# A change to a kernel

A Trainium2 kernel in raw Bass. Each change is traced through the code before it is run; then its result is given, and at the end why.

## The inputs

From the reference program:

~~~python
D_MODEL = 1024
BATCH = 1
SEQ = 1024
DEPTH = 1
DEC_BATCH = 8
DEC_SEQ = 8
PAST_LEN = 4096
PAGE_SIZE = 128
ATTN_HEADS = 4
QK_DIM = 64
V_DIM = 2 * QK_DIM
ATTN_WIDTH = ATTN_HEADS * V_DIM
QK_COLS = ATTN_HEADS * 2 * QK_DIM
ROT_DIM = QK_DIM // 4
ROPE_THETA = 500000.0
Q_BLOCK = 128
RG_WIDTH = D_MODEL - ATTN_WIDTH
RG_BLOCKS = 8
RG_BLOCK_W = RG_WIDTH // RG_BLOCKS
RG_C = 8.0
CONV_WIDTH = 4
MIX_WIDTH = ATTN_WIDTH + RG_WIDTH
IN_WIDTH = 2 * QK_COLS + ATTN_WIDTH + 2 * RG_WIDTH
PEER_HEADS = 8
PEER_KEYS = 128
PEER_EXPERTS = PEER_KEYS * PEER_KEYS
PEER_TOPK = 16
PEER_QHALF = 128
PEER_BLOCK = 128
PLE_DIM = 256
LN_EPS = 1e-5
DEEPNORM_ALPHA = (2.0 * DEPTH) ** 0.25
DEEPNORM_BETA = (8.0 * DEPTH) ** -0.25
kernel_name = 'hybrid_diffattn_rglru_peer_step'
~~~

The reference program's inputs, by name, type and shape:

~~~text
x_prompt: float32 [1, 1024, 1024]
x_sample: float32 [8, 8, 1024]
p_prompt: float32 [1, 1, 1024, 256]
p_sample: float32 [1, 8, 8, 256]
cache_k: float32 [1, 320, 128, 4, 128]
cache_v: float32 [1, 320, 128, 4, 128]
state_h: float32 [1, 8, 512]
state_conv: float32 [1, 8, 3, 512]
page_table: int32 [8, 32]
w_in: float32 [1, 1024, 2560]
lambda_q1: float32 [1, 64]
lambda_k1: float32 [1, 64]
lambda_q2: float32 [1, 64]
lambda_k2: float32 [1, 64]
subln_g: float32 [1, 128]
conv_w: float32 [1, 4, 512]
conv_b: float32 [1, 512]
rg_wa: float32 [1, 8, 64, 64]
rg_ba: float32 [1, 512]
rg_wx: float32 [1, 8, 64, 64]
rg_bx: float32 [1, 512]
rg_lambda: float32 [1, 512]
w_out: float32 [1, 1024, 1024]
ln1_g: float32 [1, 1024]
ln1_b: float32 [1, 1024]
peer_wq: float32 [1, 1024, 2048]
peer_keys: float32 [1, 8, 2, 128, 128]
peer_u: float32 [1, 16384, 1024]
peer_v: float32 [1, 16384, 1024]
ln2_g: float32 [1, 1024]
ln2_b: float32 [1, 1024]
ple_w: float32 [1, 256, 1024]
ple_gate_w: float32 [1, 1024, 1024]
ple_gate_b: float32 [1, 1024]
~~~

## The kernel

This version passes the check below. Parts that the changes do not touch are left out, as marked.

~~~python
import math
from collections import namedtuple
from contextlib import ExitStack
import concourse.bass as bass
from concourse import mybir
F32 = mybir.dt.float32
I32 = mybir.dt.int32
U32 = mybir.dt.uint32
ALU = mybir.AluOpType
BF16 = mybir.dt.bfloat16
ACT = mybir.ActivationFunctionType
AX_X = mybir.AxisListType.X
P = 128
D = 1024
KC = D // P
SEQ = 1024
NT = SEQ // P
DB, DS = 8, 8
SR = DB * DS
PAST, PAGE = 4096, 128
NPG = PAST // PAGE
H, QK, VD = 4, 64, 128
AW = H * VD
RW = D - AW
RC = RW // P
# ... lines 26 to 29 left out
PH, PK, TOPK = 8, 128, 16
NGT = 4
NDT = NT - NGT
NR = 3
# ... lines 34 to 44 left out
        self.eng, self.sem, self.n = eng, sem, 0
# ... lines 46 to 54 left out
def rows(dram, start, n):
    return dram[bass.ds(start, n), :]
def head_of(a, h):
    return a["peer_wq"].rearrange("(k p) n -> p k n", p=P)[:, :, 2 * PK * h:2 * PK * (h + 1)]
def program(nc, a, o):
    top = ExitStack()
    def maker(ctx):
        def sb(name, shape, dt=F32):
            return ctx.enter_context(nc.sbuf_tensor(name, shape, dt))
        def ps(name, shape=(P, 512)):
            return ctx.enter_context(nc.psum_tensor(name, list(shape), F32))
        sems = []
        def sem(name):
            sems.append(nc.alloc_semaphore(name=name))
            return sems[-1]
        def give_back():
            if sems:
                nc.clear_and_free_semaphores(sems)
                nc.all_engine_barrier()
        ctx.callback(give_back)
        return sb, ps, sem
    with top:
        sb, _, sem = maker(top)
        ident = sb("ident", [P, P])
        nlam = sb("nlam", [P, 1])
        g_row = sb("g_row", [P, VD])
        smask = sb("smask", [P, DS])
        cbase = sb("cbase", [P, H * DS])
        hmask = sb("hmask", [P, H])
        sel = sb("sel", [P, H * DS])
        qTs = sb("qTs", [P, H, SR])
        kTs = sb("kTs", [P, H, SR])
        mixS = sb("mixS", [P, KC, SR])
        x1_d = nc.dram_tensor("x1_scratch", (SEQ + SR, D), F32, kind="Internal").ap()
        ffn_d = nc.dram_tensor("ffn_scratch", (NGT * P, D), F32, kind="Internal").ap()
# ... lines 90 to 95 stand in the diff
        s_wq = [sem(f"s_wq{n}") for n in range(NR)]
        room = wq[:].rearrange("p k n -> p (k n)")
        kT, qT, v_all, spare = [room[:, n * 4 * D:(n + 1) * 4 * D] for n in range(4)]
        x1Td = kT.rearrange("p (k t) -> p k t", k=KC)
# ... lines 100 to 102 left out
        with ExitStack() as c1:
            sb1, _, _ = maker(c1)
# ... lines 105 to 109 left out
            mixR = sb1("mixR", [P, RC, SEQ])
            with ExitStack() as c2:
                sb2, _, sem2 = maker(c2)
# ... lines 113 to 116 left out
                def load_w_in(sp):
                    sp.dma_start(xrow, rows(a["x_prompt"], 0, P)).then_inc(s_x, 16)
# ... lines 119 to 129 left out
                constants(nc, a, maker, ident, nlam, g_row, causal, smask, cbase, hmask, sel, rgp, hba, sp4, rope,
                          load_w_in)
                projection(nc, a, o, maker, ident, rgp, hba, sp4, rope, qTs, kTs, mixS, mixR, kT, qT, v_all,
                           w_in, s_w, xrow, s_x, spare, load_w_rest)
            mixA = sb1("mixA", [P, H, SEQ])
            sb1, _, sem1 = maker(c1)
            w_out, g1, b1 = sb1("w_out", [P, KC, D]), sb1("g1", [P, D]), sb1("b1", [P, D])
            s_wo = sem1("s_wo")
            zeros = sb1("zeros", [P, 2 * D])
            def load_w_out(sp):
                wv = a["w_out"].rearrange("(k p) n -> p k n", p=P)
                for k in range(KC):
                    sp.dma_start(w_out[:, k, :], wv[:, k, :]).then_inc(s_wo, 16)
                sp.dma_start(g1[:], a["ln1_g"].to_broadcast([P, D])).then_inc(s_wo, 16)
                sp.dma_start(b1[:], a["ln1_b"].to_broadcast([P, D])).then_inc(s_wo, 16)
# ... lines 145 to 153 stand in the diff
        lq = sb("lq", [P, 4, QK])
        raw = sb("raw", [8 * RC, P])
        smT = sb("smT", [DS, P])
        w = sb("w", [P, 12, RC])
        e = sb("e", [P, 4])
        bank = ps("c_bank")
        bank2 = ps("c_bank2")
# ... lines 161 to 167 left out
        with nc.Block() as block:
            @block.sync
            def _(sp):
                for n, name in enumerate(("lambda_q1", "lambda_k1", "lambda_q2", "lambda_k2")):
                    sp.dma_start(lq[:, n, :], a[name].to_broadcast([P, QK])).then_inc(s_ld, 16)
                sp.dma_start(g_row[:], a["subln_g"].to_broadcast([P, VD])).then_inc(s_ld, 16)
# ... lines 174 to 183 left out
            def _(pool):
                pool.memset(ident[:], 0.0).then_inc(s_pool, 1)
# ... lines 186 to 188 left out
                pool.affine_select(out=ident[:], in_=ident[:], compare_op=ALU.not_equal, fill=1.0, base=0,
# ... lines 190 to 195 left out
            def _(pe):
                pe.wait_ge(s_pool, 5)
                pe.wait_ge(s_ld, 160)
                pe.transpose(bank[:, 0:8 * RC], raw[:], ident[0:8 * RC, 0:8 * RC]).then_inc(s_pe, 1)
                pe.transpose(bank2[:, 0:DS], smT[:], ident[0:DS, 0:DS]).then_inc(s_pe, 1)
# ... lines 201 to 209 left out
            def _(dve):
# ... lines 211 to 216 left out
                ch.add(dve.tensor_scalar(g_row[:], g_row[:], 1.0 - LAM_INIT, None, ALU.mult))
                dve.wait_ge(s_pe, 2)
                ch.add(dve.tensor_copy(rgp[:], bank[:, 0:8 * RC]))
                ch.add(dve.tensor_copy(smask[:], bank2[:, 0:DS]))
                ch.add(dve.tensor_reduce(sel[:], ident[:].rearrange("p (n j) -> p j n", n=4), AX_X, ALU.add))
# ... lines 222 to 258 left out
def projection(nc, a, o, maker, ident, rgp, hba, sp4, rope, qTs, kTs, mixS, mixR, kT, qT, v_all,
               w_in, s_w, xrow, s_x, spare, ahead):
    with ExitStack() as ctx:
        sb, ps, sem = maker(ctx)
# ... lines 263 to 284 left out
        B = [ps(f"p_bank{n}") for n in range(8)]
        s_rg = sem("s_rg")
        s_zero = sem("s_zero")
        s_st = sem("s_st")
# ... lines 289 to 296 left out
        with nc.Block() as block:
            @block.sync
            def _(sp):
# ... lines 300 to 305 left out
                sp.dma_start(tail[:, 0, :], a["state_conv"]).then_inc(s_st, 16)
                sp.dma_start(tail[0:DB, 1, :], a["state_h"]).then_inc(s_st, 16)
                def out_tile(t, R, kd, vd, v_src, at):
                    sp.wait_ge(s["rope"], t + 1)
                    sp.dma_start(rows(kd, at, R), qk[0:R, AW:2 * AW]).then_inc(s["kout"], 16)
                    sp.wait_ge(s["vev"], t + 1)
                    sp.dma_start(rows(vd, at, R), v_src).then_inc(s["vout"], 16)
                def prompt_tile(t):
                    sp.wait_ge(s["xps"], 2 * t + 2)
                    sp.dma_start(xrow[:], rows(xrow_d[0], t * P + P, P)).then_inc(s["x"], 16)
# ... lines 316 to 341 left out
            def _(pe):
# ... lines 343 to 352 left out
                def rg_gates(t, R):
# ... lines 354 to 357 left out
                    for m, (bank, done) in enumerate(((Rb, "r"), (Ib, "i"))):
# ... lines 359 to 361 left out
                        last.then_inc(s[done], 1)
                def channel_major(t, R, bank, col, done):
# ... lines 364 to 367 left out
                    last.then_inc(s[done], 1)
                def token_major(R, bank, col, done):
# ... lines 370 to 372 left out
                    last.then_inc(s[done], 1)
                def tile(t, R, before):
# ... lines 375 to 395 left out
                    for bank, at, done in ((B[5], 0, "qTp"), (B[6], AW, "kTp")):
# ... lines 397 to 399 left out
                        last.then_inc(s[done], 1)
# ... lines 401 to 416 left out
                pe.wait_ge(s_st, 32)
# ... lines 418 to 432 left out
            def _(act):
# ... lines 434 to 438 left out
                def rg_tail(t, R, L, dec_t):
                    G = R // L
# ... lines 441 to 506 left out
            def _(dve):
# ... lines 508 to 513 left out
                def rg_tail(t, R, L, dec_t, inp_t, hb_t, y_dst):
                    G = R // L
# ... lines 516 to 543 left out
                def conv(t, R, L, xr_t, carry):
                    G = R // L
# ... lines 546 to 583 left out
                def prompt_y(t):
                    return lambda c: mixR[:, c, bass.ds(t * P, P)].rearrange("p (g l) -> p g l", g=1)
# ... lines 586 to 615 left out
                rg_tail(NT, SR, DS, decs, inps, hbs,
                        lambda c: mixS[:, RC + c, :].rearrange("p (g l) -> p g l", g=DB))
                dve.wait_ge(s["hT"], 2)
                for c in range(RC):
                    ch.add(dve.tensor_copy(cst[:, c, :].rearrange("p (g j) -> p g j", g=DB),
# ... lines 621 to 627 stand in the diff
        qz = sb("qz", [P, NQ, 2, P])
        pm = [spare[:, n * 2 * SEQ:(n + 1) * 2 * SEQ].rearrange("p (m t) -> p m t", m=2) for n in range(2)]
        squares = [sb(f"squares{n}", [P, VD]) for n in range(2)]
# ... lines 631 to 634 left out
        mx = sb("mx", [P, NT, 2])
        nb = sb("nb", [P, NT, 2])
        z = sb("z", [P, NT, 2])
# ... lines 638 to 644 stand in the diff
        XB = OB
        ln = LayerNorm(sb, sem, "ln1", g1, b1)
        s_res = [sem(f"s_m_res{n}") for n in range(2)]
        s_st = [sem(f"s_m_st{n}") for n in range(2)]
        sx = {n: sem("s_m_" + n) for n in ("mm", "sum", "x1", "ch", "xt", "xe")}
        TILES = list(range(NGT, NT)) + list(range(NGT))
# ... lines 651 to 657 left out
        def wait(eng, sm, value):
            if not isinstance(value, int) or value > 0:
                eng.wait_ge(sm, value)
# ... lines 661 to 668 left out
        with nc.Block() as block:
            @block.sync
            def _(sp):
                def load(g):
                    sp.dma_start(res[g % 2][:], rows(a["x_prompt"], TILES[g] * P, P)).then_inc(s_res[g % 2], 16)
                ahead(sp)
                sp.wait_ge(s["zero"], 2)
                for g in gate_d:
                    flat = g.rearrange("(p e) t -> p (e t)", p=P)
                    for n in range(0, PK * P, 2 * D):
# ... lines 679 to 691 stand in the diff
            def _(pool):
                def take(hd, i):
                    for m in range(2):
# ... lines 695 to 713 left out
            def _(pe):
                def scores(hd, i):
                    G = hd * NT + i
                    pe.wait_ge(s["qh"], G + 1)
                    for m in range(2):
                        wait(pe, s["exp"], 2 * G - 1 + m if not (isinstance(hd, int) and hd + i == 0) else 0)
                        for c in range(0, (i + 1) * P, 512):
                            n = min(512, (i + 1) * P - c)
                            pe.matmul(S[m][:, c:c + n], qz[:, i % NQ, m, :],
# ... lines 723 to 726 left out
                        pe.matmul(S[m][:, i * P:i * P + P], ident16[:], causal16[:], start=False,
                                  stop=True).then_inc(s["s"], 1)
                def turn(hd, k):
                    pe.wait_ge(s["w"], hd * NT + k + 1)
                    for g, js in enumerate(blocks(k)):
                        wait(pe, s["te"], hd * NG + (groups[k - 1] if k else 0))
                        for j in js:
                            last = pe.transpose(TB[g][:, (j - 4 * g) * P:(j - 4 * g) * P + P],
                                                w[k % 2][:, j * P:j * P + P], ident[:])
# ... lines 736 to 747 left out
                def heads_turn(g):
                    wait(pe, s["ote"], g - 1)
                    pe.wait_ge(s["on"], g + 1)
                    for hd in range(H):
                        last = pe.transpose(TB[g % 2][:, hd * P:hd * P + P], oh[:, hd * NT + TILES[g], :], ident[:])
                    last.then_inc(s["ot"], 1)
                def half_mix(g, h, src, k0):
                    T = TILES[g]
                    for k in range(H):
                        last = pe.matmul(B[g % 2][h], src[:, k, T * P:T * P + P],
                                         w_out[:, k0 + k, h * 512:h * 512 + 512],
                                         start=(k0 > 0 and k == 0), stop=(k0 == 0 and k == H - 1))
                    return last
                def x1_turn(g):
                    pe.wait_ge(sx["x1"], g + 1)
                    wait(pe, sx["xe"], 2 * g)
                    for h in range(2):
                        for c in range(4):
                            k = 4 * h + c
                            last = pe.transpose(XB[h][:, c * P:c * P + P], res[g % 2][:, k * P:k * P + P], ident[:])
                        last.then_inc(sx["xt"], 1)
                walk(pe, steps)
                pe.wait_ge(s_wo, 16 * (KC + 2))
                pe.wait_ge(s["exp"], 2 * H * NT)
                for h in range(2):
                    half_mix(0, h, mixR, H)
                for g in range(4):
                    heads_turn(g)
                    if g % 2:
                        half_mix(1, g // 2, mixR, H)
                for g in range(NT):
                    wait(pe, sx["sum"], g - 1)
                    if g > 1:
                        for h in range(2):
                            half_mix(g, h, mixR, H)
                    pe.wait_ge(s["ote"], g + 1)
                    for h in range(2):
                        last = half_mix(g, h, mixA, 0)
                        if h == 1:
                            last.then_inc(sx["mm"], 1)
                        if g == 0:
                            for n in range(4 + 2 * h, 6 + 2 * h):
# ... lines 790 to 795 stand in the diff
                    G = hd * NT + i
                    wait(act, s["w"], G - 1)
                    for m in range(2):
                        act.wait_ge(s["nb"], 2 * G + m + 1)
                        act.activation(pm[i % 2][:, m, 0:(i + 1) * P], S[m][:, 0:(i + 1) * P], ACT.Exp,
# ... lines 801 to 823 left out
                for g in range(NT):
                    T = TILES[g]
# ... lines 826 to 828 left out
                def x1_turned(g):
                    for h in range(2):
                        act.wait_ge(sx["xt"], 2 * g + h + 1)
                        act.activation(x1Td[:, 4 * h:4 * h + 4, g * P:g * P + P],
                                       XB[h][:].rearrange("p (c t) -> p c t", c=4), ACT.Copy).then_inc(sx["xe"], 1)
                for g in range(NT):
                    if 0 <= g - 1 < NDT:
# ... lines 836 to 838 left out
            def _(dve):
                ch = Chain(dve, s["ch"])
                def maxima(hd, i):
                    for m in range(2):
                        dve.wait_ge(s["s"], 2 * (hd * NT + i) + m + 1)
                        ch.add(dve.tensor_reduce(mx[:, i, m:m + 1], S[m][:, 0:(i + 1) * P], AX_X, ALU.max))
# ... lines 845 to 864 left out
                dve.tensor_copy(ident16[:], ident[:]).then_inc(s["m16"], 1)
# ... lines 866 to 879 left out
                for T in TILES:
                    for n in range(T, H * NT, NT):
                        last = dve.scalar_tensor_tensor(out=oh[:, n, :], in0=oh[:, n, :], scalar=ss[:, 0, n:n + 1],
                                                        in1=g_row[:], op0=ALU.mult, op1=ALU.mult)
                    last.then_inc(s["on"], 1)
                chx = Chain(dve, sx["ch"])
                dve.wait_ge(s_wo, 16 * (KC + 2))
                for g in range(NT):
                    n = g % 2
                    dve.wait_ge(s_res[n], 16 * (g // 2 + 1))
                    dve.wait_ge(sx["mm"], g + 1)
                    for h in range(2):
                        part = res[n][:, h * 512:h * 512 + 512]
# ... lines 893 to 896 left out
                    last.then_inc(sx["sum"], 1)
                    dve.wait_ge(sx["sum"], g + 1)
                    ln.run(dve, chx, g, P, res[n]).then_inc(sx["x1"], 1)
# ... lines 900 to 933 left out
def mix_matmul(pe, banks, mc, w_out, R):
    for h in range(2):
        for k in range(KC):
# ... lines 937 to 943 stand in the diff
    NCH = PK
    NGR = NCH // 4
    UN, NOH, NPB, NRX = 4, 2, 4, 2
    NC = 4 * TOPK + (TOPK - 4) * 4
    NBAT = 2 * PH
    GP = 4
    NG = NPG // GP
    KEYS = PAST + DS
# ... lines 952 to 954 left out
    with ExitStack() as ctx:
        sb, ps, sem = maker(ctx)
# ... lines 957 to 984 left out
        first, first2 = sb("first", [P, TOPK]), sb("first2", [P, TOPK])
        idx_all = sb("idx_all", [P, NGT + 1, PH, TOPK], I32)
        gt_all = sb("gt_all", [P, NGT + 1, PH, TOPK])
# ... lines 988 to 994 stand in the diff
        ident2 = sb("ident2", [P, SR])
        pcol = sb("pcol", [P, 1])
        idf = sb("idf", [P, UN, TOPK])
        slot_of = sb("slot_of", [P, NSC, PH, TOPK], I32)
# ... lines 999 to 1008 left out
        gd = carve([P, NDT, PH, TOPK])
        i12d = [carve([P, NDT, PH, TOPK]) for n in range(2)]
# ... lines 1011 to 1013 left out
        x1Td = wq[:].rearrange("p k n -> p (k n)")[:, 0:4 * D].rearrange("p (k t) -> p k t", k=KC)
        carve = carver(wq[:].rearrange("p k n -> p (k n)")[:, 4 * D + NR * KC * 2 * PK:])
        S = carve([P, KEYS])
        x1T = [x1Td, v_flat[:, 0:4 * D].rearrange("p (k t) -> p k t", k=KC)]
# ... lines 1018 to 1031 left out
        def work(e):
            return LATE if e == NBAT else WORK[e % 2]
# ... lines 1034 to 1049 left out
        w_out = w_room.rearrange("p (k n) -> p k n", k=KC)
        x1S = w_room[:, 0:KC * SR].rearrange("p (k t) -> p k t", k=KC)
        ln = LayerNorm(sb, sem, "ln1s", xb[0], u[2])
        room = wq[:].rearrange("p k n -> p (k n)")
# ... lines 1054 to 1057 left out
        G = [room([P, NDT, 4, P]) for n in range(2)]
        gA = [room([P, DT]) for n in range(2)]
        Vd = [w_room[:, n * D:(n + 1) * D] for n in range(NVD)]
        acc = k_room[:, 0:NDT * D].rearrange("p (m d) -> p m d", m=NDT)
        WT = [e_room[:, n * 4 * DT:(n + 1) * 4 * DT].rearrange("p (c t) -> p c t", c=4) for n in range(2)]
        wg = wq[:, :, 0:D]
        wp = wq[:, 0:2, D:2 * D]
        gb, b2, g2 = [wq[:, n, D:2 * D] for n in (2, 4, 7)]
        carve = carver(wq[:, 6, D:2 * D])
        pr, prT = [carve([P, PLE]) for n in range(3)], carve([P, PLE // P, P])
        x2 = [w_room[:, n * D:(n + 1) * D] for n in (0, 2, 4)]
# ... lines 1069 to 1075 stand in the diff
        s_u = [sem(f"s_u{n}") for n in range(NU)]
        s_v = [sem(f"s_v{n}") for n in range(NV)]
        s_ud = [sem(f"s_ud{n}") for n in range(NUD)]
        s_vd = [sem(f"s_vd{n}") for n in range(NVD)]
# ... lines 1080 to 1083 left out
        ringS = [(ring[(PH + h) % NR], s_wq[(PH + h) % NR], 16 * ((PH + h) // NR + 1)) for h in range(NR)]
        ringX = [v_flat[:, n * 2 * D:(n + 1) * 2 * D].rearrange("p (k c) -> p k c", k=KC) for n in range(NRX)]
        ringS += [(ringX[n], s_wx[n], 16) for n in range(NRX)]
        ringS += [(room, done, count + 16) for room, done, count in ringS[:PH - NR - NRX]]
# ... lines 1088 to 1094 left out
        s_st = [sem(f"s_st{n}") for n in range(3)]
        names = ("kr", "kt", "kte", "zero", "const", "xt", "xTa", "xTd", "q", "qe", "qs", "sc", "sce", "rk",
                 "tk", "dts", "ex", "pt", "pgfree", "ktp", "ktpe", "S", "Se", "qst", "sn", "mx", "sx", "cj",
                 "wt", "wte", "wn", "wne", "vn", "O", "Oe", "ch", "tick", "atick", "ptick", "stick",
                 "fs", "wo", "mm", "sum", "nsq", "nsd", "on", "ot", "x1", "xg", "xst", "xs", "gb", "w2", "x2",
# ... lines 1100 to 1103 left out
        def wait(eng, sm, value):
            if value > 0:
                eng.wait_ge(sm, value)
        def turned(bank, R):
            return bank[:].rearrange("p (c t) -> p c t", c=4)[:, :, 0:R]
        def load_xn(eng, n):
            eng.dma_start(xn[n], rows(x1_d, n * P, P)).then_inc(s_xn[n], 16)
        def x_turn_pe(pe, n):
# ... lines 1112 to 1115 left out
            for r, (bank, done) in enumerate(((B[2], "xTa"), (B[3], "xTd"))):
                wait(pe, s[done], n)
                for c in range(4):
                    k = 4 * r + c
                    last = pe.transpose(bank[:, c * P:c * P + P], xn[n][:, k * P:k * P + P], ident[:])
# ... lines 1121 to 1127 left out
        def keys_pe(pe, t):
# ... lines 1129 to 1131 left out
            for c in range(4):
                m = 4 * t + c
                last = pe.transpose(B[2 + t % 2][:, c * P:c * P + P], v[6 + m // 8][:, (m % 8) * P:(m % 8) * P + P], ident[:])
# ... lines 1135 to 1139 left out
        def q_pe(pe, e, y):
            m, k = y // KC, y % KC
            h, group = BATCH[e]
            if y == 0:
                pe.wait_ge(s_wq[h % NR], 16 * (h // NR + 1))
# ... lines 1145 to 1148 left out
                wait(pe, s["qe"], 2 * (e - 1) + m + 1)
            last = pe.matmul(B[m][:], ring[h % NR][:, k, m * P:m * P + P], x1T[group][:, k, :],
                             start=(k == 0), stop=(k == KC - 1))
# ... lines 1152 to 1158 stand in the diff
            b = h // UN
            room, done, count = ringS[h]
            if h == 0 and m == 0:
                pe.wait_ge(s["xSa"], 1)
                pe.wait_ge(s["xSd"], 1)
            if m == 0:
                pe.wait_ge(done, count)
            if h % UN == 0 and m == 0:
                pe.wait_ge(s["qe"], 2 * (NBAT - 1) + b + 1)
# ... lines 1168 to 1173 left out
        def sample_q_act(act, b):
            act.wait_ge(s["qs"], UN * (b + 1))
            act.wait_ge(s["sc"], 2 * (NBAT - 2) + 2)
            act.activation(qTt[NBAT % 2][:, b, :], B[b][:], ACT.Copy).then_inc(s["qe"], 1)
        def score_pe(pe, e, r):
# ... lines 1179 to 1184 left out
            for n in range(2):
                i = 2 * r + n
                for m in range(2):
                    at = (2 * n + m) * PK
                    if e < NBAT:
# ... lines 1190 to 1311 left out
        LATE_G = NG + NPB
# ... lines 1313 to 1315 left out
        def page_free(sp, at, n):
            i, r = at // TURNS, at % TURNS
            if r < NG:
                sp.wait_ge(s["ktp"], i * NPG + r * GP + n + 1)
            elif n == 0:
                G = r if r < LATE_G else r + 1
                sp.wait_ge(s["pgfree"], i * NG + G - NG + 1)
        def pages(sp, i, between):
            for G in range(2 * NG):
                between(G)
                at = turn_of(i, G)
                dst, done = (late_pages, s_late) if G == LATE_G else (pg[at % NPB], s_pg[at % NPB])
                src = a["cache_k"] if G < NG else a["cache_v"]
                if G == NG:
                    wait(sp, s["O"], i)
                    sp.dma_start(vnew[:], rows(o["v_sample"], i * DS, DS)).then_inc(s["vn"], 16)
                if G == LATE_G:
                    sp.wait_ge(s["S"], i * (NG + 1) + NG)
                for n in range(GP):
# ... lines 1335 to 1338 left out
                    sp.dma_start(dst[:, n, :], src[bass.ds(page * PAGE, PAGE), :]).then_inc(done, 16)
# ... lines 1340 to 1346 left out
        def queries_act(act, i):
            act.wait_ge(s["S"], i * (NG + 1))
# ... lines 1349 to 1354 left out
            act.activation(kst, kTs[:, :, bass.ds(i * DS, DS)], ACT.Copy).then_inc(s["qst"], 1)
        def page_turn_pe(pe, i, g, n):
            src = page_group(pe, i, g)
            c = g * GP + n
            wait(pe, s["ktpe"], i * NPG + max(c - 1, 0))
# ... lines 1360 to 1362 left out
        def page_turn_act(act, i, g, n):
            c = g * GP + n
            if n == 0:
                act.wait_ge(s["S"], i * (NG + 1) + g)
                if g == 0 and i:
                    act.wait_ge(s["pgfree"], (i - 1) * NG + NPB + 1)
            act.wait_ge(s["ktp"], i * NPG + c + 1)
            act.activation(kTp[:, :, n * P:n * P + P], KB[c % 2][:].rearrange("p (h t) -> p h t", h=H),
                           ACT.Copy).then_inc(s["ktpe"], 1)
        def scores_pe(pe, i, g):
            pe.wait_ge(s["ktpe"], i * NPG + (g + 1) * GP)
# ... lines 1374 to 1379 left out
            last.then_inc(s["S"], 1)
        def scores_act(act, i, g):
            if g == 0:
                act.wait_ge(s["O"], i)
            act.wait_ge(s["S"], i * (NG + 1) + g + 1)
            act.activation(S[:, g * GP * P:(g + 1) * GP * P], SB_[:], ACT.Copy).then_inc(s["Se"], 1)
        def new_keys_pe(pe, i):
# ... lines 1387 to 1390 left out
            last.then_inc(s["S"], 1)
        def new_keys_dve(dve, i):
            dve.wait_ge(s["S"], i * (NG + 1) + NG + 1)
            dve.tensor_tensor(S[:, PAST:KEYS], SB_[:, 0:DS], smask[:], ALU.add).then_inc(s["sn"], 1)
        def softmax_dve(dve, ch, i, part):
            if part == 0:
                dve.wait_ge(s["Se"], i * NG + NG)
                dve.wait_ge(s["sn"], i + 1)
                ch.add(dve.tensor_reduce(sm[:, 0:1], S, AX_X, ALU.max))
                ch.sync()
                dve.tensor_scalar(sm[:, 1:2], sm[:, 0:1], -QK ** -0.5, None, ALU.mult).then_inc(s["mx"], 1)
            else:
                dve.wait_ge(s["sx"], i + 1)
                ch.add(dve.reciprocal(sm[:, 3:4], sm[:, 2:3]))
                ch.sync()
                dve.tensor_scalar(cj[:], cbase[:], sm[:, 3:4], None, ALU.mult).then_inc(s["cj"], 1)
        def softmax_act(act, i):
            act.wait_ge(s["mx"], i + 1)
            act.activation(S, S, ACT.Exp, bias=sm[:, 1:2], scale=QK ** -0.5,
                           accum_out=sm[:, 2:3]).then_inc(s["sx"], 1)
        def weights_pe(pe, i, g):
            if g == 0:
                pe.wait_ge(s["cj"], i + 1)
                pe.wait_ge(s["ktpe"], i * NPG + NPG)
                pe.sem_inc(s["tick"], 1)
                pe.matmul(SB_[0:DS, 0:H * DS], S[:, PAST:KEYS], cj[:], start=True, stop=True).then_inc(s["wn"], 1)
            pe.wait_ge(s["wte"], i * NG + g)
            pe.sem_inc(s["tick"], 1)
            for n in range(GP):
                c = (g * GP + n) * P
                last = pe.matmul(KB[0][:, n * H * DS:(n + 1) * H * DS], S[:, c:c + P], cj[:], start=True, stop=True)
# ... lines 1422 to 1445 left out
        def heads_dve(dve, ch, i):
# ... lines 1447 to 1449 left out
            ch.add(dve.tensor_scalar(om, head(0), hmask[:, 0:1], None, ALU.mult))
            for h in range(1, H):
                ch.sync()
                last = dve.scalar_tensor_tensor(out=om, in0=head(h), scalar=hmask[:, h:h + 1], in1=om,
# ... lines 1454 to 1465 left out
        Q_FIRST = 0
        FOLD, O_NORM, O_TURN, O_MIX, S_TURN = MIXED + 1, MIXED + 2, MIXED + 3, MIXED + 6, MIXED + 8
# ... lines 1468 to 1477 left out
        QE = sum(len(qs) for x, qs in QUAD_AT.items() if x <= FOLD)
        MADE_AT = {x: [q + 2 for q in qs if q + 2 < NQUAD] for x, qs in QUAD_AT.items()}
        MADE_AT[SPLIT + 1] = [0, 1]
# ... lines 1481 to 1490 stand in the diff
                if y % KC == KC - 1:
                    Q_DONE[e, y // KC] = x
                step += 1
# ... lines 1494 to 1508 stand in the diff
                    slot, used = first_slot, 0.0
                while used + 1.3 * len(MADE_AT.get(slot, ())) >= 2.5 or (slot < MIXED and slot % SEQ_SLOTS in (16, 17)):
                    slot, used = slot + 1, max(0.0, used - 2.9)
# ... lines 1512 to 1552 left out
        def scatter_pool(pool, h):
            pool.wait_ge(s["tk"], DENSE_AT[h] + 1)
            if h == 0:
                pool.wait_ge(s_gz, 16 * NSC * PK * P // (2 * D))
            for j in range(TOPK):
                for m in range(NSC):
                    if j == 0:
                        wait(pool, s_gs[m], 16 * TOPK * h)
                    pool.indirect_dma_start(gate_d[m].rearrange("e (t o) -> (e t) o", o=1),
                                            bass.IndirectOffsetOnAxis(ap=slot_of[:, m, h, j:j + 1], axis=0),
                                            gd[:, m, h, j:j + 1], None, compute_op=ALU.add).then_inc(s_gs[m], 16)
        def split_pe(pe):
            pe.wait_ge(s["tk"], DENSE_AT[PH - 1] + 1)
            pe.wait_ge(s["xTd"], UN)
            for n, src in enumerate((i12d[0][:, NSC, :, :], i12d[1][:, NSC, :, :], gd[:, NSC, :, :])):
                last = pe.transpose(B[3][:, n * P:n * P + P], src.rearrange("p h k -> p (h k)"), ident[:])
# ... lines 1569 to 1613 left out
        def quad_act(act, q):
# ... lines 1615 to 1620 left out
            if n == GB // 4 - 1:
                act.wait_ge(s["ge"], q + 1)
                act.dma_start(rows(hot_d, b * PK, PK), gst).then_inc(s_gst, 16)
# ... lines 1624 to 1629 left out
        def norm_dve(dve, ch):
# ... lines 1631 to 1645 left out
            dve.tensor_tensor(oS, oS, g_row[0:H * DS].unsqueeze(1).to_broadcast(wide), ALU.mult).then_inc(s["on"], 1)
# ... lines 1647 to 1654 left out
        def mix_turn_dve(dve):
            dve.wait_ge(s["ot"], 1)
            dve.tensor_copy(mixS[:, 0:H, :].rearrange("p h (b q) -> p h b q", b=DB),
                            SB_[:, 0:DB * H * DS].rearrange("p (b h q) -> p h b q", b=DB, h=H)).then_inc(s["sum"], 1)
        def mix_pe(pe):
            pe.wait_ge(s["sum"], 1)
            pe.wait_ge(s["wo"], 16 * KC)
            mix_matmul(pe, KB, mixS, w_out, SR).then_inc(s["mm"], 1)
# ... lines 1663 to 1685 left out
        def first_pe(pe, x):
# ... lines 1687 to 1701 left out
            step = {FOLD: fold_pe, O_TURN: mix_turn_pe, O_MIX: mix_pe, S_TURN: sample_turn_pe}.get(x)
# ... lines 1703 to 1706 left out
        def refill(act, f):
            act.dma_start(ring[f % NR], head_of(a, (f + NR) % PH)).then_inc(s_wq[f % NR], 16)
        def first_act(act, x):
# ... lines 1710 to 1724 left out
            if S_Q <= x < S_Q + PH - NR - NRX:
                act.wait_ge(s["qs"], x - S_Q + 1)
                room, done, _ = ringS[x - S_Q]
                act.dma_start(room, head_of(a, NR + NRX + x - S_Q)).then_inc(done, 16)
# ... lines 1729 to 1736 left out
            step = {O_NORM: norm_act, O_MIX + 1: lambda act: ln.deviation(act, 0, SR), S_TURN: sample_turn_act}.get(x)
# ... lines 1738 to 1773 left out
        def load_v(sp, c):
            wait(sp, s["dO"], 2 * NDT * (c // 4 - 1))
# ... lines 1776 to 1813 left out
        def dense_gate_dve(dve, c):
            n = c // 4
            if c % 4 == 0:
                dve.wait_ge(s_g[n % 2], 16 * NDT * (n // 2 + 1))
                wait(dve, s["dO"], 2 * NDT * (n - 1))
# ... lines 1819 to 1839 left out
        def dense_add_dve(dve, n, m):
            i = n * NDT + m
            for b in range(2):
                dve.wait_ge(s["dO"], 2 * i + b + 1)
                wait(dve, s["dadd"], 2 * (i - NDT) + b + 1)
                part = acc[:, m, b * 512:b * 512 + 512]
                if i == 0 and b == 0:
                    dve.wait_ge(s["tk"], NBAT + 1)
# ... lines 1848 to 1885 left out
        def gather_pool(pool, x):
            if x < NPOS:
# ... lines 1888 to 1890 left out
                if x == NGT * PH * TOPK:
                    pool.wait_ge(s["tk"], NBAT + 1)
# ... lines 1893 to 1915 left out
        def gates_dve(dve, k):
            t, h = gather_tile(k)
            if k == NGT * PH:
                dve.wait_ge(s["tk"], NBAT + 1)
# ... lines 1920 to 1936 left out
        def load_x(sp, t):
            wait(sp, s["ufree"], TOPK * PH * (t - 1))
            if t < NGT:
                sp.dma_start(xb[t % 2][:], rows(x1_d, t * P, P)).then_inc(s_xb[t % 2], 16)
            else:
                for h in range(2):
                    sp.dma_start(xb[t % 2][h * SR:(h + 1) * SR, :], rows(x1_d, SEQ, SR)).then_inc(s_xb[t % 2], 16)
        def store_f(sp, t):
            sp.wait_ge(s["vfree"], TOPK * PH * (t + 1))
            sp.dma_start(rows(ffn_d, t * P, P), facc[t % 2][:]).then_inc(s_fst[t % 2], 16)
# ... lines 1947 to 1955 left out
        def out_load(sp, q):
# ... lines 1957 to 1960 left out
            sp.dma_start(row(q)[0:R, :], rows(x1_d, T * P, R)).then_inc(s_in[n], 16)
            if T < NGT - 1:
                sp.wait_ge(s_fst[T % 2], 16 * (T // 2 + 1))
                if q > 2:
                    sp.wait_ge(s_st[n], 16 * (q // 3))
                sp.dma_start(f[n][0:R, :], rows(ffn_d, T * P, R)).then_inc(s_in[n], 16)
        def out_load_p(sp, q):
# ... lines 1968 to 1972 left out
            sp.dma_start(pr[n][0:R, :], rows(src, at, R)).then_inc(s_pr[n], 16)
        def out_store(sp, q):
# ... lines 1975 to 1978 left out
            sp.dma_start(rows(dst, at, R), f[n][0:R, :]).then_inc(s_st[n], 16)
        def loaded(q):
            return sum(32 if ORDER[p] < NGT - 1 else 16 for p in range(q % 3, q + 1, 3) if p)
        def out_turn_pe(pe, q):
            R = rows_at(q)
            if q == 0:
                pe.wait_ge(s["dTe"], 2 * NCH)
                pe.wait_ge(s["dO"], 2 * NDT * (NGR - 1))
# ... lines 1987 to 1993 left out
        def out_turn_act(act, q):
            R = rows_at(q)
            if q == 0:
                act.wait_ge(s["dO"], 2 * NDT * (NGR - 1))
# ... lines 1998 to 2001 left out
        def out_turn_p_pe(pe, q):
            R, n = rows_at(q), q % 3
            if q == 0:
                pe.wait_ge(s["dadd"], 2 * NGR * NDT)
            pe.wait_ge(s_pr[n], 16 * (q // 3 + 1))
            wait(pe, s["pT"], q)
            for c in range(PC):
                last = pe.transpose(PB[:, c * P:c * P + R], pr[n][0:R, c * P:c * P + P], ident[0:R, 0:R])
# ... lines 2010 to 2059 left out
        def out_norm_dve(dve, ch, q):
# ... lines 2061 to 2064 left out
            elif T < NT:
                dve.wait_ge(s["dadd"], 2 * NGR * NDT)
# ... lines 2067 to 2077 left out
        def out_bias_dve(dve, q, h):
# ... lines 2079 to 2084 left out
            if h == 0:
                wait(dve, s_st[n], 16 * (q // 3))
# ... lines 2087 to 2099 left out
                                     op0=ALU.mult, op1=ALU.add).then_inc(s["y"], 1)
        with nc.Block() as block:
            @block.sync
# ... lines 2103 to 2108 stand in the diff
                        for n in range(2):
                            load_xn(sp, n)
# ... lines 2111 to 2118 stand in the diff
                sp.dma_start(x1n[0:SR, :], a["x_sample"]).then_inc(s["x1"], 16)
                sp.dma_start(ln.g[0:SR, :], a["ln1_g"].to_broadcast([SR, D])).then_inc(s["xg"], 16)
                sp.dma_start(ln.b[0:SR, :], a["ln1_b"].to_broadcast([SR, D])).then_inc(s["xg"], 16)
                wv = a["w_out"].rearrange("(k p) n -> p k n", p=P)
                for k in range(KC):
                    if k == 6:
                        sp.wait_ge(s["ot"], 1)
                    sp.dma_start(w_out[:, k, :], wv[:, k, :]).then_inc(s["wo"], 16)
                sp.wait_ge(s["xst"], 1)
                sp.dma_start(rows(x1_d, SEQ, SR), x1n[0:SR, :]).then_inc(s["xs"], 16)
# ... lines 2129 to 2134 left out
                for c in range(4):
                    load_v(sp, c)
                load_x(sp, 1)
# ... lines 2138 to 2143 stand in the diff
                pool.iota(pcol[:], pattern=[[0, 1]], base=0, channel_multiplier=1,
                          allow_small_or_imprecise_dtypes=True).then_inc(s["zero"], 1)
                for h in range(PH):
# ... lines 2147 to 2157 left out
            def _(dve):
                ch = Chain(dve, s["ch"])
                dve.wait_ge(s["zero"], 2)
                ch.add(dve.tensor_tensor(ident2[:], ident[:, 0:SR], ident[:, SR:P], ALU.add))
# ... lines 2162 to 2172 left out
        with nc.Block() as block:
            @block.sync
            def _(sp):
                for x in range(NCH):
                    slot_sp(sp, x)
                    if x == 16:
                        sp.wait_ge(s["tk"], NBAT + 1)
# ... lines 2180 to 2185 left out
                sp.wait_ge(s["dO"], 2 * NDT * (NGR - 1))
# ... lines 2187 to 2197 left out
                sp.wait_ge(s["dO"], 2 * NDT * NGR)
# ... lines 2199 to 2205 left out
                for n in range(3):
                    sp.wait_ge(s_st[n], 16 * len(range(n, NQ, 3)))
# ... lines 2208 to 2235 left out
            def _(act):
                dense_turn_act(act, 0)
                for at in range(TAIL):
                    x = chunk_at(at)
                    if at == start_of(x):
                        slot_act(act, x)
                        if x == 3:
                            rank_gate_act(act, NBAT)
# ... lines 2244 to 2351 left out
~~~

## The check

Each version is built for the chip and then run in the instruction-level simulator with its race detector on. The run must end, and the outputs must be finite and agree with the reference within bounds. A version can fail by a data race, a semaphore race, a deadlock, NaN or inf, wrong values, a read of memory that it has not written, or a refusal by the build. The simulator fills memory that was never written with NaN and refuses most reads of bytes that still belong to an earlier tile.

## Change 1, to the kernel above

~~~diff
--- before.py
+++ after.py
@@ -90,6 +90,8 @@
         gate_d = [nc.dram_tensor(f"gate_scratch{n}", (PK * PK, P), F32, kind="Internal").ap() for n in range(NSC)]
         hot_d = nc.dram_tensor("gate_hot", (P // GB * PK, PK * GB), F32, kind="Internal").ap()
         s_gz = sem("s_gz")
+        pt = sb("pt", [1, DB * PAST // PAGE], I32)
+        s_pt, s_x1st = sem("s_pt"), sem("s_x1st")
         wq = sb("wq", [P, KC, 2 * PH * PK])
         ring = [wq[:].rearrange("p k n -> p (k n)")[:, 4 * D + n * KC * 2 * PK:4 * D + (n + 1) * KC * 2 * PK]
                 .rearrange("p (k c) -> p k c", k=KC) for n in range(NR)]
@@ -145,9 +147,12 @@
             def load_wq(sp):
                 for h in range(NR):
                     sp.dma_start(ring[h], head_of(a, h)).then_inc(s_wq[h], 16)
+            q_banks = maker(top)[1]("q_banks", (P, 2 * 512))
             prompt_attention_mix(nc, a, maker, ident, nlam, g_row, causal, kT, qT, v_all, mixA, spare, load_w_out, zeros,
-                                 gate_d, s_gz, mixR, x1_d, w_out, g1, b1, s_wo, load_wq, x1Td)
-        peer(nc, a, o, maker, ident, cbase, smask, hmask, sel, g_row, qTs, kTs, mixS, x1_d, ffn_d, gate_d, hot_d, s_gz, wq, ring, s_wq)
+                                 gate_d, s_gz, mixR, x1_d, w_out, g1, b1, s_wo, load_wq, x1Td, ring, s_wq, pt, s_pt, s_x1st,
+                                 q_banks)
+        peer(nc, a, o, maker, ident, cbase, smask, hmask, sel, g_row, qTs, kTs, mixS, x1_d, ffn_d, gate_d, hot_d, s_gz, wq, ring, s_wq, pt, s_pt,
+             s_x1st, q_banks)
 def constants(nc, a, maker, ident, nlam, g_row, causal, smask, cbase, hmask, sel, rgp, hba, sp4, rope, ahead):
     with ExitStack() as ctx:
         sb, ps, sem = maker(ctx)
@@ -621,7 +626,7 @@
                                            xrs[:, c, :, DS:DS + CW - 1]))
                 dve.tensor_copy(hst[:], hbs[:, :, :, DS:DS + 1].rearrange("p c g o -> p c (g o)")).then_inc(s["stc"], 1)
 def prompt_attention_mix(nc, a, maker, ident, nlam, g_row, causal, kT, qT, v_all, mixA, spare, ahead, zeros, gate_d, s_gz,
-                         mixR, x1_d, w_out, g1, b1, s_wo, load_wq, x1Td):
+                         mixR, x1_d, w_out, g1, b1, s_wo, load_wq, x1Td, ring, s_wq, pt, s_pt, s_x1st, q_banks):
     with ExitStack() as ctx:
         sb, ps, sem = maker(ctx)
         NQ = 4
@@ -638,7 +643,7 @@
         rz = sb("rz", [P, NT, 2])
         ss = sb("ss", [P, 3, H * NT])
         res = [sb(f"res{n}", [P, D]) for n in range(2)]
-        S = [ps(f"a_s{m}", (P, 2 * 512)) for m in range(2)]
+        S = [q_banks, ps("a_s1", (P, 2 * 512))]
         TB = [ps(f"a_t{n}") for n in range(2)]
         OB = [ps(f"a_o{n}") for n in range(2)]
         B = [[S[n][:, 512 * h:512 * h + 512] for h in range(2)] for n in range(2)]
@@ -679,13 +684,15 @@
                         sp.dma_start(flat[:, n:n + 2 * D], zeros[:]).then_inc(s_gz, 16)
                 for g in range(2):
                     load(g)
+                sp.dma_start(pt[:], a["page_table"]).then_inc(s_pt, 16)
                 sp.wait_ge(s["o"], H * NT)
                 load_wq(sp)
                 for g in range(NT):
                     sp.wait_ge(sx["x1"], g + 1)
-                    sp.dma_start(rows(x1_d, TILES[g] * P, P), res[g % 2][:]).then_inc(s_st[g % 2], 16)
-                    sp.wait_ge(s_st[g % 2], 16 * (g // 2 + 1))
+                    done = s_st[g % 2] if g + 2 < NT else s_x1st
+                    sp.dma_start(rows(x1_d, TILES[g] * P, P), res[g % 2][:]).then_inc(done, 16)
                     if g + 2 < NT:
+                        sp.wait_ge(done, 16 * (g // 2 + 1))
                         sp.wait_ge(sx["xt"], 2 * min(g + 1, NDT))
                         load(g + 2)
             @block.gpsimd
@@ -790,6 +797,13 @@
                                 heads_turn(n)
                     if 0 <= g - 1 < NDT:
                         x1_turn(g - 1)
+                pe.wait_ge(sx["sum"], NT - 1)
+                pe.wait_ge(sx["xe"], 2 * NDT)
+                pe.wait_ge(s_wq[0], 16)
+                for m in range(2):
+                    for k in range(KC):
+                        pe.matmul(B[0][m], ring[0][:, k, m * P:m * P + P], x1Td[:, k, :],
+                                  start=(k == 0), stop=(k == KC - 1))
             @block.scalar
             def _(act):
                 def exps(hd, i):
@@ -937,7 +951,8 @@
             last = pe.matmul(banks[h][0:R, :], mc[:, k, 0:R], w_out[:, k, h * 512:h * 512 + 512],
                              start=(k == 0), stop=(k == KC - 1))
     return last
-def peer(nc, a, o, maker, ident, cbase, smask, hmask, sel, g_row, qTs, kTs, mixS, x1_d, ffn_d, gate_d, hot_d, s_gz, wq, ring, s_wq):
+def peer(nc, a, o, maker, ident, cbase, smask, hmask, sel, g_row, qTs, kTs, mixS, x1_d, ffn_d, gate_d, hot_d, s_gz, wq, ring, s_wq, pt, s_pt, s_x1st,
+         q_banks):
     NU, NV, NUD, NVD = 4, 8, 3, 8
     LAG, WEIGH = 7, 5
     DT = NDT * P
@@ -988,7 +1003,6 @@
         act16 = [sb(f"act{n}", [P, TOPK]) for n in range(2)]
         gi = [sb(f"gi{n}", [P, TOPK]) for n in range(2)]
         w16 = [sb(f"w16{n}", [P, TOPK]) for n in range(2)]
-        pt = sb("pt", [1, DB * NPG], I32)
         sm = sb("sm", [P, 4])
         cj = sb("cj", [P, H * DS])
         rs = sb("rs", [H * DS, 3, DB])
@@ -1069,7 +1083,7 @@
         f = [w_room[:, n * D:(n + 1) * D] for n in (1, 3, 5)]
         x2T = [e_room[:, n * D:(n + 1) * D].rearrange("p (k t) -> p k t", k=KC) for n in range(2)]
         ln2 = LayerNorm(sb, sem, "ln2", g2, b2)
-        B = [ps(f"e_b{n}") for n in range(8)]
+        B = [q_banks[:, 512 * n:512 * n + 512] for n in range(2)] + [ps(f"e_b{n}") for n in range(2, 8)]
         ACC, QB, TB, KB, SB_, OB = B[0:2], B[2], B[3], B[4:6], B[6], B[7]
         HOT = [B[3], B[7]]
         TQ, AQ, OQ = B[2:4], B[4:6], (B[0:2], B[6:8])
@@ -1152,7 +1166,7 @@
             if k == KC - 1:
                 last.then_inc(s["q"], 1)
         def q_act(act, e, m):
-            act.wait_ge(s["q"], 2 * e + m + 1)
+            wait(act, s["q"], 2 * (e - 1) + m + 1)
             wait(act, s["sc"], 2 * (e - 2) + 2)
             act.activation(qTt[e % 2][:, m, :], B[m][:], ACT.Copy).then_inc(s["qe"], 1)
         def sample_q_pe(pe, h, m):
@@ -1481,10 +1495,11 @@
         S_Q = S_TURN + 1
         S_SCORE = S_Q + 9
         Q_AT, Q_DONE = {}, {}
-        x, step = Q_FIRST, 0
+        Q_DONE[0, 0] = Q_DONE[0, 1] = 0
+        x, step = Q_FIRST, 2 * KC
         while step < NBAT * 2 * KC:
             c = x % SEQ_SLOTS
-            n = 8 if x < 2 else 0 if x < 8 else 3 if 16 <= c < 20 else 0 if c % 8 == 7 or c in (3, 11, 27) else 1
+            n = 2 if x < 5 else 0 if x < 8 else 3 if 16 <= c < 20 else 0 if c % 8 == 7 or c in (3, 11, 27) else 1
             for _ in range(min(n, NBAT * 2 * KC - step)):
                 e, y = step // (2 * KC), step % (2 * KC)
                 Q_AT.setdefault(x, []).append((e, y))
@@ -1494,15 +1509,15 @@
             x += 1
         Q_OUT, SCORE_AT, SCORED_AT, RANK, EXP_AT = {}, {}, {}, {}, {}
         for (e, m), x in Q_DONE.items():
-            Q_OUT[x + 1] = (e, m)
+            Q_OUT[x + 1 if e else m] = (e, m)
         for e in range(NBAT + 1):
             for r in range(2):
-                x = Q_DONE[e, 1] + 2 + 2 * r if e < NBAT else S_SCORE + r
+                x = (Q_DONE[e, 1] + 2 + 2 * r if e else 4 + r) if e < NBAT else S_SCORE + r
                 SCORE_AT[x], SCORED_AT[x + 1] = (e, r), (e, r)
         COST = {"top": 1.6, "pairs": 2.0, "best": 1.5, "place": 1.7, "index": 3.7, "gate": 1.4}
         slot, used = 0, 0.0
         for e in range(NBAT):
-            ready = Q_DONE[e, 1] + 4
+            ready = Q_DONE[e, 1] + 4 if e else 5
             for name, n in RANK_STEPS:
                 first_slot = ready + (2 if name == "top" and n >= 4 else 0)
                 if slot < first_slot:
@@ -2103,6 +2118,7 @@
             def _(sp):
                 def rows_between(G):
                     if G == 1:
+                        sp.wait_ge(s_x1st, 32)
                         kv = a["peer_keys"].rearrange("(g q p) d -> g p q d", q=8, p=P)
                         for g in range(2):
                             sp.dma_start(v[6 + g].rearrange("p (q d) -> p q d", q=8), kv[g]).then_inc(s["kr"], 16)
@@ -2111,8 +2127,7 @@
                     if G == 2:
                         for n in range(2, UN):
                             load_xn(sp, n)
-                sp.dma_start(pt[:], a["page_table"]).then_inc(s["pt"], 16)
-                sp.wait_ge(s["pt"], 16)
+                sp.wait_ge(s_pt, 16)
                 for i in range(DB):
                     pages(sp, i, rows_between if i == 0 else lambda G: None)
                 sp.wait_ge(s["O"], DB)
@@ -2138,6 +2153,7 @@
                 load_g(sp, 0)
             @block.gpsimd
             def _(pool):
+                pool.wait_ge(s_x1st, 32)
                 pool.memset(qst, 0.0)
                 pool.iota(iota[:], pattern=[[1, PK]], base=0, channel_multiplier=0,
                           allow_small_or_imprecise_dtypes=True).then_inc(s["zero"], 1)
~~~

### Trace

1. Hunks in order.
 - `program`: `pt` [1, 256] I32 (1024 bytes), `s_pt` and `s_x1st` go to `top`. `q_banks` (two PSUM banks) is entered on `top` before attention. Both calls get new arguments.
 - Attention: `S[0]` becomes `q_banks`. `sp` loads `pt`. The last two x1 stores signal `s_x1st` and are not waited on there. PE gains 16 matmuls into `B[0][m]`.
 - `peer`: local `pt` goes, and `B[0]`, `B[1]` become slices of `q_banks`. `q_act` counts `s["q"]` from e-1. Slot tables for e=0 are hand-set and `Q_AT` starts at step 16.
 - `peer` streams: `sp` waits `s_x1st` 32 at G==1 and `s_pt` 16 at the start. Pool waits `s_x1st` 32 first.

2. PSUM space. In attention: `q_banks` 2, `a_s1` 2, `a_t` 2, `a_o` 2, which is 8 banks. In `peer`: 2 plus `e_b2..e_b7`, which is 8. `maker(top)` adds a `give_back` whose `sems` is empty, so nothing is cleared twice. At entry of `q_banks`, `projection` has closed its eight banks. Each 512-column slice is one 2 KiB bank, so every matmul output stays inside one bank. PSUM fits.

3. SBUF space. `pt` now also lives during projection and attention, 1 KiB per partition more there. The total cannot be formed, because allocations are left out. In `peer` it only moves.

4. Are the new matmul operands ready? `x1Td` is the [P, 8, 512] view of `kT`. `x1_turned(g)` runs for g=0..3 and gives `xe` two increments each, so 8; `pe.wait_ge(sx["xe"], 2 * NDT)` with NDT=4 is 8. The turns for g-1=0..3 are issued before the new wait. `ring[0]` arrives by `load_wq`, with increment 16 on `s_wq[0]`, and PE waits for 16. The operands are [P,128] stationary and [P,512] moving in SBUF, fp32 into PSUM: legal. Every byte has a writer.

5. Is `B[0]` free? g=6 uses `B[0]`, g=7 uses `B[1]`. DVE increments `sx["sum"]` after reading each g, so value 7 covers g=6, and `pe.wait_ge(sx["sum"], NT - 1)` is 7. The mm for g=6 and g=7 stand before this wait, so DVE can advance. Could `load_wq` depend on these matmuls? It waits only `s["o"]` 32, issued earlier in the walk. No cycle. Each bank gets `start` at k=0 and `stop` at k=7. As the Trainium skill's PSUM page describes, the first flag clears bits over that bank only, so m=1 does not disturb m=0.

6. ACT's reading of these banks. `q_act(0, m)` now evaluates `wait(act, s["q"], m - 1)`: values -1 and 0, no wait. The last matmul has no increment. What separates the two is the end of one `nc.Block` and `give_back` with `nc.all_engine_barrier()` at the close of the attention context. The PSUM page warns that a trailing sequencer instruction is no completion signal while a drain is. Whether the block end drains is not printed. Other handovers across blocks have the same form: the old first Pool `memset(qst)` follows attention's engine accesses with no semaphore. This gives support for the ordering but no full proof.

7. Semaphore counts. `s["q"]` gets its first increment from e=1, m=0: value 1. `q_act(1,0)` waits 2*0+0+1 = 1 and `q_act(1,1)` waits 2. Last trip e=15, m=1: wait 30, increments 2*15=30. `qe` still gets two per e including e=0, so `2 * (e - 1) + m + 1` in `q_pe` remains right: e=1 wants 1 and 2. `sample_q_pe` wants 2*15+b+1 = 31 at b=0, with the 32 batch increments available. Printed users of `s["q"]` agree. Any omitted user would need the same shift.

8. New schedule by hand. Slots 0..4 take two steps each: e=1, y=0..9. y=7 falls in slot 3, so `Q_OUT[4]=(1,0)`. Slots 5..7 take none. Slot 8 onwards takes one each except c=11: y=10,11,12 at 8,9,10 and 13,14,15 at 12,13,14 if `SEQ_SLOTS` exceeds 14. `Q_DONE[1,1]=14`, output at 15, scores at 16 and 18. e=0 has outputs at 0 and 1, scores at 4 and 5, scored at 5 and 6. No key collides here.

9. Same-slot dependence: in slot 0 PE's first e=1 matmul wants `qe` 1, which ACT gives in slot 0. Could ACT stand earlier in that slot on a PE page turn that follows this matmul? The orders inside `first_pe` and `first_act` are left out. Slot 5 raises the like question for score r=1 against the copy of r=0, if both use one bank; the bank is left out. The sample scores have the same spacing, `S_SCORE + r`. Neither place shows a cycle in print.

10. Does e=1 need group 1 before its transposes? `BATCH` is left out. If `BATCH[1]` were group 1, slot 0 would wait on turns fed by DMAs at G==1. The three-deep ring allows head 1 of group 0 there, but the printed lines do not settle it.

11. Ranking for e=0: `ready` is 5, as the old 1+4. Score r=0 is copied at slot 5, and a DVE "top" in slot 5 simply waits for it. Steps n>=4 go to slot 7 or later, after the copy at 6.

12. Unwaited x1 stores. g=6 and g=7 read `res[0]`, `res[1]` and write rows of tiles 2 and 3. The DMA page says that completion comes only with the full semaphore, so the barrier does not cover them. DRAM side: `load_xn` 0..3 is issued at G==1 or later, after `sp.wait_ge(s_x1st, 32)`; 32 is the total of exactly two stores. Stores for g=0..5 keep their waits: `s_st[1]` 48 at g=5.

13. SBUF side of the same stores: who may overwrite old `res` early? Pool waits first. DVE waits `s["zero"]` 2, after Pool. `sp` at G==0 writes `pg[0]` unguarded. `res` lay above `mixR`, `mixA`, `w_out` and `zeros`, over 80 KiB past the end of `top`, so only late `peer` tensors overlap it. The place of `pg` is left out. This is the leading possible race.

14. `pt`: loaded in attention under `s_pt`, and `sp.wait_ge(s_pt, 16)` stands before `pages`. Size DB*PAST//PAGE = 256, equal to DB*NPG. Writer and reader agree.

15. Weighing. The printed counts, banks and operands agree. What remains are possible faults: first a race between the in-flight `res` stores and `pg`, then a slot-order deadlock in slot 0. The riskiest new access is ACT's unwaited read of `q_banks` at e=0, closed by the block end and `nc.all_engine_barrier()` as far as print shows. The forecast is a pass with moderate confidence.

Verdict before the run: it passes the check (chance of passing: 66 in 100).

### Result

The version passed the check.

## Why change 1 passed

A near version read memory that it had not written, or went out of bounds:

~~~text
RuntimeError: Attempt to read data for psum tensor e_b0 (id: 17) accessed memory that's potentially conflicting with
  - a_s0 (line 65, 
~~~

From that version to this one:

~~~diff
--- before.py
+++ after.py
@@ -148,8 +148,10 @@
                 for h in range(NR):
                     sp.dma_start(ring[h], head_of(a, h)).then_inc(s_wq[h], 16)
+            q_banks = maker(top)[1]("q_banks", (P, 2 * 512))
             prompt_attention_mix(nc, a, maker, ident, nlam, g_row, causal, kT, qT, v_all, mixA, spare, load_w_out, zeros,
-                                 gate_d, s_gz, mixR, x1_d, w_out, g1, b1, s_wo, load_wq, x1Td, ring, s_wq, pt, s_pt, s_x1st)
+                                 gate_d, s_gz, mixR, x1_d, w_out, g1, b1, s_wo, load_wq, x1Td, ring, s_wq, pt, s_pt, s_x1st,
+                                 q_banks)
         peer(nc, a, o, maker, ident, cbase, smask, hmask, sel, g_row, qTs, kTs, mixS, x1_d, ffn_d, gate_d, hot_d, s_gz, wq, ring, s_wq, pt, s_pt,
-             s_x1st)
+             s_x1st, q_banks)
 def constants(nc, a, maker, ident, nlam, g_row, causal, smask, cbase, hmask, sel, rgp, hba, sp4, rope, ahead):
     with ExitStack() as ctx:
@@ -625,5 +627,5 @@
                 dve.tensor_copy(hst[:], hbs[:, :, :, DS:DS + 1].rearrange("p c g o -> p c (g o)")).then_inc(s["stc"], 1)
 def prompt_attention_mix(nc, a, maker, ident, nlam, g_row, causal, kT, qT, v_all, mixA, spare, ahead, zeros, gate_d, s_gz,
-                         mixR, x1_d, w_out, g1, b1, s_wo, load_wq, x1Td, ring, s_wq, pt, s_pt, s_x1st):
+                         mixR, x1_d, w_out, g1, b1, s_wo, load_wq, x1Td, ring, s_wq, pt, s_pt, s_x1st, q_banks):
     with ExitStack() as ctx:
         sb, ps, sem = maker(ctx)
@@ -642,5 +644,5 @@
         ss = sb("ss", [P, 3, H * NT])
         res = [sb(f"res{n}", [P, D]) for n in range(2)]
-        S = [ps(f"a_s{m}", (P, 2 * 512)) for m in range(2)]
+        S = [q_banks, ps("a_s1", (P, 2 * 512))]
         TB = [ps(f"a_t{n}") for n in range(2)]
         OB = [ps(f"a_o{n}") for n in range(2)]
@@ -950,5 +952,6 @@
                              start=(k == 0), stop=(k == KC - 1))
     return last
-def peer(nc, a, o, maker, ident, cbase, smask, hmask, sel, g_row, qTs, kTs, mixS, x1_d, ffn_d, gate_d, hot_d, s_gz, wq, ring, s_wq, pt, s_pt, s_x1st):
+def peer(nc, a, o, maker, ident, cbase, smask, hmask, sel, g_row, qTs, kTs, mixS, x1_d, ffn_d, gate_d, hot_d, s_gz, wq, ring, s_wq, pt, s_pt, s_x1st,
+         q_banks):
     NU, NV, NUD, NVD = 4, 8, 3, 8
     LAG, WEIGH = 7, 5
@@ -1081,5 +1084,5 @@
         x2T = [e_room[:, n * D:(n + 1) * D].rearrange("p (k t) -> p k t", k=KC) for n in range(2)]
         ln2 = LayerNorm(sb, sem, "ln2", g2, b2)
-        B = [ps(f"e_b{n}") for n in range(8)]
+        B = [q_banks[:, 512 * n:512 * n + 512] for n in range(2)] + [ps(f"e_b{n}") for n in range(2, 8)]
         ACC, QB, TB, KB, SB_, OB = B[0:2], B[2], B[3], B[4:6], B[6], B[7]
         HOT = [B[3], B[7]]
~~~

The change moves the first query product (e=0) into attention's block, so its result must survive in PSUM from one context to the next. It could most easily have broken there. `q_banks = maker(top)[1]("q_banks", (P, 2 * 512))` enters the tensor on `top`, attention uses it as `S = [q_banks, ps("a_s1", (P, 2 * 512))]`, and `peer` reads it through `B = [q_banks[:, 512 * n:512 * n + 512] for n in range(2)] + ...`. Writer and reader name one tensor that is still allocated.

The near version had the same 16 matmuls but wrote them into `a_s0`, a tensor of attention's own context, and read the m=0 result as `e_b0`, a new `peer` tensor that `peer` never wrote before `q_act(act, 0, 0)`. Its message names exactly that pair: a read of `e_b0` that conflicts with `a_s0`. The deciding rule comes from the check's statement and the message: the simulator refuses most reads of bytes that still belong to an earlier tile, this one among them.

Order is a separate matter. `q_act` for e=0 waits on nothing, so it rests on the block end and `nc.all_engine_barrier()`. The simulator accepted this order; how the block end drains PE is not printed, and no chip run shows it.

The trace in hindsight. The forecast was right. Step 15 names the unwaited read of `q_banks` at e=0 as the riskiest access, but steps 6 and 15 close it by barrier order only, and step 2 treats `q_banks` as a matter of space; that one tensor must carry the name from writer to reader is never said, though step 4 ends "Every byte has a writer". Step 7 recounts correctly: `s["q"]` reaches 30 for the batches and `qe` 32.

Steps 9, 10 and 13 rest on left-out lines: the orders in `first_pe` and `first_act`, `BATCH`, and the place of `pg`. The pass settles the slot-order doubts for deadlock and shows no race reported between the late `res` stores and early `peer` writes. Step 6's doubt about completion at the block end stays open for a chip.

To carry over. When a result is produced in one context and first read in a later one, check that writer and reader use the same tensor, allocated in a scope that encloses both, besides checking the order between them.
